# Two-sequence conditioned encoder block with recurrent mixing, Fourier mixing and feed-forward

A Trainium2 kernel in Tile, and a series of changes to it. Each change is traced through the code, then its result is given.

The kernel runs a prompt of 512 rows and a sample of 1024 rows through a mixing part (gated recurrence beside a Fourier transform) and a feed-forward part. Work is a list of `Step` objects whose `mm`, `post`, `pre` and `loads` hooks issue matmuls, evictions, preparation and transfers, with side steps inserted by `weave` and `place`. The weights of a `Unit` arrive in `raw` tiles (3 slots) and are split into an F32R `hi` and a remainder `lo` in `hl` tiles (4 slots), and products are formed in three passes. Activations share 40 `big` slots, and PSUM is used as 4 `ps` tiles of two banks each. In `pq_steps`, sums and differences of mirrored rows meet the folded weights of `wxb`, and `dft_steps` then takes cosine and sine columns from the result.

## The inputs

The reference program's inputs, by name, type and shape:

~~~text
x_prompt: float32 [1, 512, 1024]
x_sample: float32 [1, 1024, 1024]
c_prompt: float32 [1, 1024]
c_sample: float32 [1, 1024]
w_ada: float32 [1, 1024, 6144]
b_ada: float32 [1, 6144]
g_pre_mix: float32 [1, 1024]
w_in: float32 [1, 1024, 4608]
conv_w: float32 [1, 4, 1024]
conv_b: float32 [1, 1024]
w_lru_a: float32 [1, 2, 8, 128, 128]
b_lru_a: float32 [1, 2, 1024]
w_lru_x: float32 [1, 2, 8, 128, 128]
b_lru_x: float32 [1, 2, 1024]
lru_lambda: float32 [1, 2, 1024]
w_a_out: float32 [1, 1024, 1024]
w_b_out: float32 [1, 512, 1024]
w_o: float32 [1, 1024, 1024]
g_post_mix: float32 [1, 1024]
g_pre_ffn: float32 [1, 1024]
w_up: float32 [1, 1024, 5632]
ffn_conv_w: float32 [1, 3, 5632]
ffn_conv_b: float32 [1, 5632]
w_down: float32 [1, 2816, 1024]
g_post_ffn: float32 [1, 1024]
~~~

## The kernel

This version passes the check below. Parts that the changes do not touch are left out, as marked.

~~~python
import math
from contextlib import ExitStack
import numpy as np
import concourse.bass as bass
import concourse.tile as tile
from concourse import mybir
from concourse._compat import with_exitstack
F32 = mybir.dt.float32
F32R = mybir.dt.float32r
AF = mybir.ActivationFunctionType
ALU = mybir.AluOpType
PSUM = bass.MemoryType.PSUM
DRAM = bass.MemoryType.DRAM
D = 1024
KT = D // 128
HEADS = 8
DFF = 2816
FT = DFF // 128
GRP = 4
NPQ = 512
NCOS = 260
HALF = 258
WIDE = 1032
EPS = 1e-6
BIG_BUFS = 40
RAW_BUFS = 3
HL_BUFS = 4
AHEAD = 3
PAIR_AHEAD = 2
LOAD_AHEAD = 5
V_CONVW = 0
V_CONVB = 32
V_BLRU = 40
V_LAM = 72
V_GPM = 88
V_GOM = 96
V_GPF = 104
V_GOF = 112
V_BADA = 120
V_FW = 168
V_FB = 300
V_C = 344
V_END = 360
class Seq:
    def __init__(self, name, idx, n, x, y):
        self.name, self.idx, self.n, self.x, self.y = name, idx, n, x, y
        self.nf = 1024 // n
        self.tt = n // 128
        self.chunks = n // 512
        self.groups = KT // self.nf
        self.pq_tiles = self.tt // 2
class Unit:
    def __init__(self, src, cols, mix=False, on_act=False, whole=True):
        self.src, self.cols, self.mix, self.on_act, self.whole = src, cols, mix, on_act, whole
        self.raw = self.hi = self.lo = None
class Step:
    def __init__(self, mm=None, post=None, unit=None, pre=None, loads=()):
        self.mm, self.post, self.unit, self.pre, self.loads = mm, post, unit, pre, loads
class Enc:
    def __init__(self, ctx, tc, a, outs):
        self.tc, self.nc, self.a = tc, tc.nc, a
        self.const = ctx.enter_context(tc.tile_pool(name="const", bufs=1))
        self.sb = ctx.enter_context(tc.tile_pool(name="sb", bufs=1))
        self.psp = ctx.enter_context(tc.tile_pool(name="psp", bufs=4, space=PSUM))
        self.dr = ctx.enter_context(tc.tile_pool(name="dr", bufs=1, space=DRAM))
        self.uid = 0
        self.late = []
        self.grow = {}
        self.cvec = {}
        self.now = 0
        self.p = Seq("p", 0, 512, a["x_prompt"], outs[0])
        self.s = Seq("s", 1, 1024, a["x_sample"], outs[1])
    def nm(self, s):
        self.uid += 1
        return f"{s}{self.uid}"
    def big(self, shape, dtype=F32, name="b"):
        return self.sb.tile(shape, dtype, tag="big", bufs=BIG_BUFS, name=self.nm(name))
    def small(self, cols=1):
        return self.sb.tile([128, cols], F32, tag="small", bufs=32, name=self.nm("sm"))
    def ps(self, shape):
        return self.psp.tile(shape, F32, tag="ps", bufs=4, name=self.nm("ps"))
    def dram(self, shape, name):
        return self.dr.tile(shape, F32, tag=name, name=name)
    def split(self, hi, lo, src, act=False, keep=None):
        nc = self.nc
        if act:
            nc.scalar.activation(out=hi, in_=src, func=AF.Copy)
        else:
            nc.vector.tensor_copy(hi, src)
        nc.vector.tensor_tensor(out=lo, in0=src[:, 0:keep], in1=hi[:, 0:keep].bitcast(F32), op=ALU.subtract)
    def split_all(self, pairs):
        nc = self.nc
        for out, src in pairs:
            nc.scalar.activation(out=out[:, 0, :], in_=src, func=AF.Copy)
        for out, src in pairs:
            nc.vector.tensor_tensor(out=out[:, 1, :], in0=src, in1=out[:, 0, :].bitcast(F32), op=ALU.subtract)
    def load_unit(self, u):
        u.raw = self.sb.tile([128, u.cols], F32, tag="raw", bufs=RAW_BUFS, name=self.nm("raw"))
        self.nc.sync.dma_start(out=u.raw, in_=u.src)
    def prep_unit(self, u):
        hl = self.sb.tile([128, 2, u.cols], F32R, tag="hl", bufs=HL_BUFS, name=self.nm("hl"))
        u.hi, u.lo = hl[:, 0, :], hl[:, 1, :]
        src = u.raw
        if u.mix:
            nc = self.nc
            src = self.big([128, u.cols], name="wb")
            ab = u.raw[:, 0:512].rearrange("p (s c) -> p s c", s=2)
            nc.vector.tensor_tensor(out=src[:, 0:256], in0=ab[:, 0, :], in1=ab[:, 1, :], op=ALU.add)
            nc.vector.tensor_tensor(out=src[:, 256:512], in0=ab[:, 1, :], in1=ab[:, 0, :], op=ALU.subtract)
            nc.vector.tensor_copy(src[:, 512:640], u.raw[:, 512:640])
        if u.mix:
            self.split(u.hi, u.lo[:, 0:512], src, keep=512)
            nc.vector.tensor_tensor(
                out=u.hi[64:96, 512:640], in0=src[64:96, 512:640], in1=u.hi[64:96, 512:640].bitcast(F32), op=ALU.subtract)
            return
        self.split(u.hi, u.lo, src, act=u.on_act)
    def defer(self, fn, d):
        self.late.append((self.now + d, fn))
    def begin(self, steps):
        self.steps = steps
        self.units = [s for s in steps if s.unit is not None or s.pre is not None]
        self.ld = self.pp = self.rl = 0
    def load_to(self, k):
        while self.ld < min(len(self.units), k):
            if self.units[self.ld].unit is not None:
                self.load_unit(self.units[self.ld].unit)
            self.ld += 1
    def prep_to(self, k):
        while self.pp < min(len(self.units), k):
            self.load_to(self.pp + 1)
            u = self.units[self.pp]
            if u.pre is not None:
                u.pre()
            if u.unit is not None and u.unit.whole:
                self.prep_unit(u.unit)
            self.pp += 1
            self.load_to(self.pp + RAW_BUFS)
    def emit(self):
        pos = 0
        for i, s in enumerate(self.steps):
            while self.rl < min(len(self.steps), i + LOAD_AHEAD + 1):
                for f in self.steps[self.rl].loads:
                    f()
# ... lines 144 to 164 left out
    def mmul(self, *args, **kw):
        self.nc.tensor.matmul(*args, **kw)
    def trans(self, *args):
        self.nc.tensor.transpose(*args)
    def passes(self, u, xh, xl):
        return ((u.hi, xh), (u.hi, xl), (u.lo, xh))
    def fm_mm(self, outs, u, col0, xh, xl, first=True, last=True):
        nk = len(xh)
        for k in range(nk):
# ... lines 174 to 178 left out
    def km_mm(self, outs, lhs, u, nk, ncol, first, last):
        for j in range(nk):
            for o, out in enumerate(outs):
                lh, ll = lhs(j, o)
                w = slice(j * ncol, (j + 1) * ncol)
                for q, (l, r) in enumerate(((lh, u.hi), (lh, u.lo), (ll, u.hi))):
                    self.mmul(
                        out, lhsT=l, rhs=r[:, w],
                        start=(first and j == 0 and q == 0), stop=(last and j == nk - 1 and q == 2))
    def fm_chunks(self, sq, ps, f):
        cols = [slice(c * 512, (c + 1) * 512) for c in range(sq.chunks)]
        return [(ps[:, f, c], c) for c in cols]
    def fm_steps(self, sq, table, tiles, xh, xl, post, on_act=False):
        box = {}
        steps = []
        for f, m in enumerate(tiles):
            u = Unit(table[m], KT * 128, on_act=on_act)
            def mm(u=u, f=f):
                if f == 0:
                    box["ps"] = self.ps([128, sq.nf, sq.n])
                self.fm_mm(self.fm_chunks(sq, box["ps"], f), u, 0, xh(), xl())
            steps.append(Step(mm=mm, unit=u))
        steps[-1].post = lambda: post(box.pop("ps"))
        return steps
    def setup(self):
        nc, a = self.nc, self.a
        self.hrow = {q.name: self.dram([KT, 128, q.n], "hrow" + q.name) for q in (self.p, self.s)}
        self.wxb = self.dram([KT, 128, NPQ], "wxb")
        self.ident = self.const.tile([128, 128], F32, name="ident")
        self.fold = self.const.tile([128, 128], F32, name="fold")
        self.vec = self.const.tile([128, V_END], F32, name="vec")
        self.ones = self.const.tile([128, 128], F32, name="ones")
        self.odd = self.const.tile([1, HALF], F32R, name="odd")
        self.mhalf = self.const.tile([128, 1], F32, name="mhalf")
        self.halfb = self.const.tile([128, 32], F32, name="halfb")
        self.k2 = self.const.tile([128, 16], F32, name="k2")
        self.nk4 = self.const.tile([128, 16], F32, name="nk4")
        self.mod = self.const.tile([128, 6, 2, 8], F32, name="mod")
        self.gs = self.const.tile([128, 2, 2, 8], F32, name="gs")
        self.gtg = self.const.tile([128, 2, 2, 8], F32, name="gtg")
        self.cact = self.const.tile([128, 8, 16, 2], F32, name="cact")
# ... lines 220 to 255 left out
    def cond_step(self):
        nc = self.nc
        raw = []
        def ld():
            for s in range(2):
                raw.append(self.big([128, 1024], name="c"))
                nc.sync.dma_start(out=raw[s], in_=self.a["c"][s:s + 1, :].to_broadcast([128, 1024]))
        def post():
            for s in range(2):
                t = self.cvec[s] = self.big([128, 1024], name="cs")
                nc.scalar.activation(out=t, in_=raw[s], func=AF.Tanh, scale=0.5)
                nc.vector.scalar_tensor_tensor(out=t, in0=t, scalar=1.0, in1=raw[s], op0=ALU.add, op1=ALU.mult)
            raw.clear()
        return Step(loads=[ld], post=post)
    def ada_steps(self, job):
        nc = self.nc
        box = {}
        def ld(k):
            def f():
                box[k] = self.big([128, 1024], name="ada")
                nc.sync.dma_start(out=box[k], in_=self.a["w_adaT"][job - 2, k])
            return f
        def dot(k, s):
            def f():
                w = box.pop(k) if s else box[k]
                out = w if s else self.big([128, 1024], name="adap")
                nc.vector.scalar_tensor_tensor(
                    out=out, in0=w, scalar=0.5, in1=self.cvec[s], op0=ALU.mult, op1=ALU.mult,
                    accum_out=self.mod[:, job, s, k:k + 1])
            return f
        def out():
            bias = self.vec[:, V_BADA + job * 8:V_BADA + job * 8 + 8]
            sub, kind = divmod(job, 3)
            for s in range(2):
                m = self.mod[:, job, s, :]
                nc.vector.tensor_tensor(out=m, in0=m, in1=bias, op=ALU.add)
            for s in range(2):
                m = self.mod[:, job, s, :]
                if kind == 1:
                    nc.vector.scalar_tensor_tensor(
                        out=self.gs[:, sub, s, :], in0=m, scalar=1.0, in1=self.vec[:, V_GPF:V_GPF + 8],
                        op0=ALU.add, op1=ALU.mult)
                if kind == 2:
                    g = self.vec[:, (V_GOM, V_GOF)[sub]:(V_GOM, V_GOF)[sub] + 8]
                    nc.vector.tensor_tensor(out=self.gtg[:, sub, s, :], in0=m, in1=g, op=ALU.mult)
        steps = [Step(loads=[] if s else [ld(k)], post=dot(k, s)) for k in range(8) for s in range(2)]
        steps += [Step(post=out)]
        if job % 3 == 2:
            steps += [Step(), Step(), Step(), Step(mm=lambda: self.gate_rows(job // 3))]
        return steps
    def gate_rows(self, sub):
# ... lines 307 to 309 left out
        sb = self.sb.tile([16, 128], F32, tag="gaterow", bufs=1, name=self.nm("gr"))
        nc.vector.tensor_copy(sb, ps)
        self.grow[sub] = self.dram([16, 128], f"grow{sub}")
        self.defer(lambda: nc.sync.dma_start(out=self.grow[sub], in_=sb), 1)
    def gate_steps(self, sq, sub, box):
        def ld():
            box["gate"] = self.big([128, 1024], name="gate")
            src = self.grow[sub].rearrange("(s k) c -> s (k c)", s=2)[sq.idx:sq.idx + 1, :]
            self.nc.sync.dma_start(out=box["gate"], in_=src.to_broadcast([128, 1024]))
        return [Step(post=ld)]
    def fold_loads(self):
        nc = self.nc
        nc.sync.dma_start(out=self.fold, in_=self.a["fold"])
        tiles = []
        for g in range(4):
            tiles.append(self.big([128, 1024], name="wxbt"))
            nc.sync.dma_start(out=tiles[g], in_=self.a["wxbT"][g])
        return tiles
    def fold_in(self, tiles, out, ks):
        nc = self.nc
        for k in ks:
            ps = self.ps([128, 2, 512])
            v = ps[:, 0, :].rearrange("p (g c) -> p g c", g=4)
            for g in range(4):
                self.mmul(
                    v[:, g, :], lhsT=tiles[g][:, k * 128:(k + 1) * 128], rhs=self.fold,
                    start=True, stop=True)
            w = self.big([128, NPQ], name="wxf")
            nc.scalar.activation(
                out=w[:, 0:252].rearrange("p (g c) -> p g c", g=4), in_=v[:, :, 0:63], func=AF.Copy)
            nc.scalar.activation(
                out=w[:, 260:512].rearrange("p (g c) -> p g c", g=4), in_=v[:, :, 65:128], func=AF.Copy)
            nc.vector.tensor_copy(w[:, 252:260].rearrange("p (a g) -> p g a", a=2), v[:, :, 63:65])
            out.append(w)
    def norm_rows(self, x, later):
        nc = self.nc
        ss = self.small()
        rs = self.small()
        xn = self.big([128, 1024], name="xn")
        nc.scalar.activation(out=xn, in_=x, func=AF.Square, accum_out=ss)
        self.rstd(rs, ss)
        def scale():
            if later:
                nc.scalar.activation(out=xn, in_=x, func=AF.Copy, scale=rs[:, 0:1])
            else:
                nc.vector.tensor_scalar(out=xn, in0=x, scalar1=rs[:, 0:1], scalar2=None, op0=ALU.mult)
        if later:
            self.defer(scale, 1)
        else:
            scale()
        return xn
# ... lines 361 to 365 left out
    def h_steps(self, sq, src, sub, box, quads=False):
        nc = self.nc
        xn = []
        box["hi"], box["lo"] = [], []
        rows = []
        def ld(t):
            def f():
                x = self.big([128, 1024], name="x")
                nc.sync.dma_start(out=x, in_=src[t * 128:(t + 1) * 128, :])
                rows.append(x)
            return f
        def norm(t):
            return lambda: xn.append(self.norm_rows(rows[t], True))
        def tr(g):
            def f():
                ps = self.ps([128, sq.nf, sq.n])
                for i in range(sq.nf):
                    k = g * sq.nf + i
                    for t in range(sq.tt):
                        self.trans(
                            ps[:, i, t * 128:(t + 1) * 128], xn[t][:, k * 128:(k + 1) * 128], self.ident)
                n = sq.n
                h = self.big([128, sq.nf, n], name="h")
                for i in range(sq.nf):
                    k = g * sq.nf + i
                    nc.scalar.activation(
                        out=h[:, i, 0:n], in_=ps[:, i, :], func=AF.Identity,
                        scale=self.gs[:, sub, sq.idx, k:k + 1], bias=self.mod[:, 3 * sub, sq.idx, k:k + 1])
                if quads:
                    blocks(h)
                    return
                hi = self.big([128, sq.nf, n], F32R, name="hh")
                lo = self.big([128, sq.nf, n], F32R, name="hl")
                self.split(hi, lo, h)
                for i in range(sq.nf):
                    box["hi"].append(hi[:, i, :])
                    box["lo"].append(lo[:, i, :])
                if sub == 0:
                    self.defer(lambda: nc.sync.dma_start(
                        out=self.hrow[sq.name][g * sq.nf:(g + 1) * sq.nf].rearrange("k p n -> p k n"), in_=h), 1)
            def blocks(h):
                for c in range(2):
                    t = self.big([128, 2, 512], F32R, name="hx")
                    self.split(t[:, 0, :], t[:, 1, :], h[:, 0, c * 512:(c + 1) * 512])
                    box.setdefault((g // 4, c), []).append(t)
            return f
        a = [Step(loads=[ld(t)], post=norm(t)) for t in range(sq.tt)]
        b = [Step(mm=tr(g)) for g in range(sq.groups)]
        return a, b
    def lead_in(self, sq, src, jobs, hb, sizes):
        nc, a = self.nc, self.a
        hb["hi"], hb["lo"] = [], []
        x, xn, ada, w, ps, tr, sb = [], [], {}, {}, {}, {}, {}
        parts = [(sum(sizes[:i]), nk) for i, nk in enumerate(sizes)]
        def load(q):
# ... lines 421 to 429 left out
            for j, (nm, g, _) in enumerate(jobs):
                t = w[q, j] = self.big([128, sq.nf, nk * 128], name="lw")
                nc.sync.dma_start(
                    out=t, in_=a[nm][g * sq.nf:(g + 1) * sq.nf, :, cols].rearrange("m p c -> p m c"))
        def split_w(q, j, wait=False):
            cols = sq.nf * parts[q][1] * 128
            u = Unit(None, cols)
# ... lines 437 to 445 left out
        def ada_mm(q):
# ... lines 447 to 460 left out
            sb[q] = self.sb.tile([32 * ng, n], F32, tag="adasb", bufs=1, name=self.nm("adasb"))
            nc.vector.tensor_copy(sb[q], acc)
        def ada_out(q):
# ... lines 464 to 471 left out
            for s in (sq.idx, 1 - sq.idx):
# ... lines 473 to 480 left out
                nc.vector.scalar_tensor_tensor(
                    out=self.gs[:, 0, s, k0:k0 + nk], in0=self.mod[:, 1, s, k0:k0 + nk], scalar=1.0,
                    in1=self.vec[:, V_GPM + k0:V_GPM + k0 + nk], op0=ALU.add, op1=ALU.mult)
        def turn(q, i):
            k0, nk = parts[q]
            nk = min(2, nk - i)
            tr[q, i] = self.ps([128, nk, 512])
            for f in range(nk):
                k = k0 + i + f
                for t in range(4):
                    self.trans(tr[q, i][:, f, t * 128:(t + 1) * 128], xn[t][:, k * 128:(k + 1) * 128], self.ident)
        def modulate(q, i, then=None):
            k0, nk = parts[q]
            nk = min(2, nk - i)
            h = self.big([128, nk, 512], name="h")
            hi = self.big([128, nk, 512], F32R, name="hh")
            lo = self.big([128, nk, 512], F32R, name="hl")
            t = tr.pop((q, i))
            for f in range(nk):
                k = k0 + i + f
                nc.scalar.activation(
                    out=h[:, f, :], in_=t[:, f, :], func=AF.Identity,
                    scale=self.gs[:, 0, sq.idx, k:k + 1], bias=self.mod[:, 0, sq.idx, k:k + 1])
            for f in range(nk):
                self.split(hi[:, f, :], lo[:, f, :], h[:, f, :])
                hb["hi"].append(hi[:, f, :])
                hb["lo"].append(lo[:, f, :])
                if f == 0 and then is not None:
                    then()
            nc.sync.dma_start(
                out=self.hrow[sq.name][k0 + i:k0 + i + nk].rearrange("k p n -> p k n"), in_=h)
        taps = self.fold_loads()
        for t in range(4):
            x.append(self.big([128, 1024], name="x"))
            nc.sync.dma_start(out=x[t], in_=src[t * 128:(t + 1) * 128, :])
        load(0)
        self.setup_vec()
        load(1)
        wxf = []
        for t in range(4):
            xn.append(self.norm_rows(x[t], False))
            self.fold_in(taps, wxf, range(2 * t, 2 * t + 2))
        del x
        turn(0, 0)
        ada_mm(0)
        ada_out(0)
        low = split_w(0, 0, wait=True)
        modulate(0, 0, low)
        split_w(0, 1)
# ... lines 530 to 582 left out
    def lru_step(self, sq, g, box, hs):
# ... lines 584 to 587 left out
        th = {}
        def mm():
            xc, hi, lo = box[g]
            for d in range(2):
# ... lines 592 to 639 left out
        def post():
            self.defer(s1, 0)
            self.defer(s2, 1)
            self.defer(s3, 1)
        return Step(mm=mm, post=post, unit=u)
    def spill_post(self, dst):
        def post(ps):
            t = self.big(list(ps.shape), name="sg")
            self.nc.scalar.activation(out=t, in_=ps, func=AF.Tanh, scale=0.5)
            self.defer(lambda: self.nc.sync.dma_start(out=dst, in_=t.rearrange("p f n -> p (f n)")), 1)
        return post
    def mix_heads(self, sq, hb, hs, sig, lead=0):
        xh, xl = (lambda: hb["hi"]), (lambda: hb["lo"])
        xc = {}
        def tiles(g):
            return range(g * sq.nf, (g + 1) * sq.nf)
        def proj(nm, g, post):
            return self.fm_steps(sq, self.a[nm], tiles(g), xh, xl, post, on_act=sq.nf == 1)
        fill = [(nm, g, self.spill_post(sig[w, g])) for g in range(sq.groups) for w, nm in enumerate(("w_ga", "w_gb"))]
        jobs = []
        for g in range(sq.groups):
            jobs.append(("w_xa", g, lambda ps, g=g: self.conv_a(sq, ps, g, xc)))
            jobs.append(fill.pop(0))
            if g:
                jobs += [g - 1, fill.pop(0)]
        jobs += fill[:1] + [sq.groups - 1] + fill[1:]
        steps = []
        for j in jobs[lead:]:
            if isinstance(j, int):
                steps.append(self.lru_step(sq, j, xc, hs))
            else:
                steps += proj(*j)
        return jobs[:lead], steps
    def ya_steps(self, sq, hb, hs, yb):
        nc = self.nc
        steps = []
        yb["hi"], yb["lo"] = [], []
        def post(ps, g):
            gl = self.big([128, sq.nf, sq.n], name="gl")
            nc.scalar.activation(out=gl, in_=ps, func=AF.Gelu_apprx_tanh)
            nc.vector.scalar_tensor_tensor(out=gl, in0=hs[g], scalar=0.5, in1=gl, op0=ALU.mult, op1=ALU.mult)
            hs.pop(g)
            hi = self.big([128, sq.nf, sq.n], F32R, name="yh")
            lo = self.big([128, sq.nf, sq.n], F32R, name="yl")
            self.split(hi, lo, gl, act=True)
            for f in range(sq.nf):
                yb["hi"].append(hi[:, f, :])
                yb["lo"].append(lo[:, f, :])
        for g in range(sq.groups):
            tiles = range(g * sq.nf, (g + 1) * sq.nf)
            steps += self.fm_steps(sq, self.a["w_ya"], tiles, lambda: hb["hi"], lambda: hb["lo"],
                                   lambda ps, g=g: post(ps, g), on_act=True)
        steps[-1].post, last = None, steps[-1].post
        def done():
            last()
            hb.clear()
        steps[-1].post = done
        return steps
    def pair_up(self, sq, h, eo):
        nc = self.nc
        n, m = sq.n, sq.n // 2
        for x in h:
            nc.vector.tensor_copy(x[:, :, n:n + 1], x[:, :, m:m + 1])
            t = self.big([128, sq.nf, 2, m], name="eo")
            back = x[:, :, n:m:-1]
            nc.vector.tensor_tensor(out=t[:, :, 0, :], in0=x[:, :, 0:m], in1=back, op=ALU.add)
            nc.vector.tensor_tensor(out=t[:, :, 1, :], in0=x[:, :, 0:m], in1=back, op=ALU.subtract)
            hi = self.big([128, sq.nf, 2, m], F32R, name="eh")
            lo = self.big([128, sq.nf, 2, m], F32R, name="el")
            self.split(hi, lo, t, act=True)
            eo += [(hi[:, i], lo[:, i]) for i in range(sq.nf)]
    @staticmethod
    def both(a, b):
        def f():
            if a is not None:
                a()
            b()
        return f
    def pq_steps(self, sq, pq, before):
        nc = self.nc
        steps = []
        n, nt = sq.n, sq.pq_tiles
        box, eo = {}, []
        parts = (slice(0, NCOS), slice(NCOS, NPQ))
        rows = {}
        def ld(j):
            def f():
                rows[j] = []
                for i in range(2 // sq.nf):
                    k = 2 * j + i
                    x = self.big([128, sq.nf, n + 2], name="hr")
                    nc.sync.dma_start(
                        out=x[:, :, 0:n], in_=self.hrow[sq.name][k:k + sq.nf].rearrange("k p n -> p k n"))
                    rows[j].append(x)
            return f
        def pair(j):
            return lambda: self.pair_up(sq, rows.pop(j), eo)
        for j in range(KT // 2):
            u = Unit(self.wxb[2 * j:2 * j + 2].rearrange("k p c -> p k c"), 2 * NPQ, on_act=True)
            def mm(u=u, j=j):
                if j == 0:
                    box["ps"] = [self.ps([128, 2, 512]) for _ in range(nt // 2 + 1)]
                    box["out"] = [box["ps"][t // 2][:, t % 2, :] for t in range(nt)]
                    box["row"] = box["ps"][-1][0:1, 0, 0:NCOS]
                for i in range(2):
                    k = 2 * j + i
                    hi, lo = eo.pop(0)
                    wh, wl = u.hi[:, i * NPQ:(i + 1) * NPQ], u.lo[:, i * NPQ:(i + 1) * NPQ]
                    end = k == KT - 1
                    for t in range(nt):
                        for c, cols in enumerate(parts):
                            x = slice(t * 128, (t + 1) * 128)
                            for q, (l, r) in enumerate(((hi, wh), (hi, wl), (lo, wh))):
                                self.mmul(
                                    box["out"][t][:, cols], lhsT=l[:, c, x], rhs=r[:, cols],
                                    start=(k == 0 and c == 0 and q == 0), stop=(end and c == 1 and q == 2),
                                    skip_group_check=True)
                    for q, (l, r) in enumerate(((hi, wh), (hi, wl), (lo, wh))):
                        self.mmul(box["row"], lhsT=l[:, 1, 0:1], rhs=r[:, 0:NCOS],
                                  start=(k == 0 and q == 0), stop=(end and q == 2))
            def post():
                for t in range(nt):
                    pq[t] = self.big([128, 2, NPQ], F32R, name="pq")
                self.split_all([(pq[t], box["out"][t]) for t in range(nt)])
                r = self.big([1, NCOS], name="row")
                nc.scalar.activation(out=r, in_=box["row"], func=AF.Copy, scale=0.5 / math.sqrt(n))
                pq["row"] = self.big([1, 2, NCOS], F32R, name="rowhl")
                self.split(pq["row"][:, 0, :], pq["row"][:, 1, :], r)
                box.clear()
            steps.append(Step(mm=mm, unit=u, post=post if j == KT // 2 - 1 else None))
        for j in range(KT // 2):
            st = (before + steps)[len(before) - PAIR_AHEAD + j]
            st.post = self.both(st.post, pair(j))
            st = (before + steps)[len(before) - PAIR_AHEAD - 1 + j]
            st.post = self.both(st.post, ld(j))
        return steps
    def dft_steps(self, sq, pq, z):
        nc = self.nc
        steps = []
        nch = sq.n // 512
        nk = sq.pq_tiles
        parts = (("cos", ((0, 128), (128, 256), (132, 260))), ("sin", ((260, 388), (388, 512))))
        for c in range(nch):
            for name, cols in parts:
                box = {}
                u = Unit(self.a[f"{name}_{sq.name}"][c], nk * HALF)
                def mm(u=u, name=name, cols=cols, box=box):
                    box["ps"] = [self.ps([128, 2, 512]) for _ in range((len(cols) + 1) // 2)]
                    outs = [box["ps"][o // 2][0:b - a, o % 2, 0:HALF] for o, (a, b) in enumerate(cols)]
# ... lines 789 to 821 left out
    def merge_steps(self, sq, yb, z, sig, mg):
# ... lines 823 to 827 left out
        for g in range(sq.groups):
            box = {}
            def ld(w, g=g, box=box):
                def f():
                    box[w] = self.big([128, nf, n], name="sg")
                    nc.sync.dma_start(out=box[w].rearrange("p f n -> p (f n)"), in_=sig[w, g])
                return f
# ... lines 835 to 900 left out
    def rows_steps(self, sq, table, act, gate, src, dst, last=False, fsrc=None):
# ... lines 902 to 904 left out
        for t0 in range(0, sq.tt, 4):
            rows, sums, xres = {}, {}, {}
            for half in range(2):
                box, held = {}, []
                for ku in range(nku):
                    u = Unit(table[half, ku], 1024, on_act=True)
                    hold = {}
                    def pre(ku=ku, hold=hold, t0=t0):
                        hi = self.big([128, 2, 512], F32R, name="ah")
                        lo = self.big([128, 2, 512], F32R, name="al")
# ... lines 915 to 920 left out
                        hold["x"] = (hi, lo)
                    def mm(u=u, ku=ku, hold=hold, box=box):
                        if ku == 0:
                            box["ps"] = [self.ps([128, 2, 512]) for _ in range(2)]
# ... lines 925 to 932 left out
                            def f():
                                act[k] = self.big([128, 1, 1024], name="fq")
                                nc.sync.dma_start(out=act[k][:, 0, :], in_=fsrc[k])
# ... lines 936 to 939 left out
                            def f():
                                xres[o] = self.big([128, 1024], name="xr")
                                nc.sync.dma_start(out=xres[o], in_=src[(t0 + o) * 128:(t0 + o + 1) * 128, :])
                            return f
                        loads = [ldx(o) for o in range(4)]
                    def evict(os, half=half, box=box, rows=rows, sums=sums):
                        for o in os:
# ... lines 947 to 950 left out
                            junk = self.sb.tile([128, 512], F32, tag="junk", bufs=1, name=self.nm("junk"))
# ... lines 952 to 956 left out
                        for o in os:
                            p = box["ps"][o // 2][:, o % 2, :]
                            cols = slice(half * 512, (half + 1) * 512)
                            nc.vector.tensor_tensor(
                                out=rows[o][:, cols], in0=p, in1=gate["gate"][:, cols], op=ALU.mult)
                    def finish(o, rows=rows, sums=sums, xres=xres, t0=t0, split=False):
                        rs = self.small()
                        nc.gpsimd.tensor_tensor(out=rs, in0=sums[o][:, 1:2], in1=self.mhalf, op=ALU.pow)
# ... lines 965 to 972 left out
                    def post(half=half, evict=evict, finish=finish):
                        evict((0, 1))
                        evict((2, 3))
                        if half == 1:
                            for o in range(4):
                                self.defer(finish(o), o // 2 + 1)
                    if last and t0 == sq.tt - 4 and half == 1 and ku >= nku - 2:
                        held.append((u, hold))
                        if ku == nku - 1:
                            def mm(box=box, held=held, evict=evict, finish=finish):
                                outs = [box["ps"][o // 2][:, o % 2, :] for o in range(4)]
                                for o in (0, 2, 1, 3):
# ... lines 985 to 997 left out
        return steps
    def quad_sums(self, hb):
        nc = self.nc
        steps = []
        for j in range(KT // 2):
# ... lines 1003 to 1009 left out
            def sums(box=box):
# ... lines 1011 to 1019 left out
                for key, t in (("t1", t1), ("t3", t3), ("t2", t2), ("t4", t4)):
                    box[key] = t
            def parts(keys, box=box):
                def f():
                    for key in keys:
                        x = self.big([128, 2, 512], F32R, name="hx")
                        self.split(x[:, 0, :], x[:, 1, :], box[key], act=True)
                        hb.setdefault(key, []).append(x)
                return f
            def both(join=join, sums=sums):
                join()
                sums()
            steps += [Step(post=both), Step(post=parts(("t1", "t2", "t3", "t4")))]
        return steps
    def up_quads(self, sq, hb, dst, plain):
# ... lines 1035 to 1040 left out
                def f():
                    box[key] = self.big([128, 1024], name="cf")
                    nc.scalar.activation(
                        out=box[key], in_=c, func=AF.Identity, scale=self.vec[:, V_FW + 3 * m + 1:V_FW + 3 * m + 2],
                        bias=self.vec[:, V_FB + m:V_FB + m + 1])
                return f
            def tap(c, m, key, t):
                def f():
                    o, i = (slice(1, 1024), slice(0, 1023)) if t == 0 else (slice(0, 1023), slice(1, 1024))
                    nc.vector.scalar_tensor_tensor(
                        out=box[key][:, o], in0=c[:, i], scalar=self.vec[:, V_FW + 3 * m + t:V_FW + 3 * m + t + 1],
                        in1=box[key][:, o], op0=ALU.mult, op1=ALU.add)
# ... lines 1053 to 1086 left out
        for g in range(plain, FT):
            ua, ub = (Unit(table[m], KT * 128, whole=False) for m in (FT + g, g))
            b, w = {}, {}
            def part(i, src, w=w):
                if ring["n"] % 2 == 0:
                    ring["t"] = self.sb.tile([128, 2, 1024], F32R, tag="hl", bufs=HL_BUFS, name=self.nm("wq"))
# ... lines 1093 to 1097 left out
                self.defer(lambda: nc.vector.tensor_tensor(out=lo, in0=src, in1=hi.bitcast(F32), op=ALU.subtract), 0)
            def pre(i, ua=ua, ub=ub, b=b, part=part):
                a1, a2 = (slice(0, 512), slice(512, 1024))
                def add(key, x, y, op):
# ... lines 1102 to 1107 left out
                def f():
                    if i == 0:
                        part(i, ua.raw[:, a1])
                    if i == 1:
                        add("s1", ub.raw[:, a1], ub.raw[:, a2], ALU.add)
                        part(i, add("s2", b["s1"], ua.raw[:, a1], ALU.subtract))
                    if i == 2:
                        part(i, b["s1"])
                    if i == 3:
                        part(i, add("s3", ua.raw[:, a1], ub.raw[:, a1], ALU.subtract))
                    if i == 4:
                        part(i, ua.raw[:, a2])
                    if i == 5:
                        part(i, add("s4", ua.raw[:, a2], b["s2"], ALU.subtract))
                    if i == 6:
                        part(i, ub.raw[:, a2])
                return f
            def mm(i, x, ps, half, b=b, w=w):
                def f():
                    if i in (0, 2):
                        b[ps] = self.ps([128, 2, 512])
                    hi, lo = w.pop(i)
                    for j in range(KT // 2):
                        for q, (l, r) in enumerate(((hi, 0), (hi, 1), (lo, 0))):
                            self.mmul(
                                b[ps][:, half, :], lhsT=l[:, j * 128:(j + 1) * 128], rhs=hb[x][j][:, r, :],
                                start=(i < 4 and j == 0 and q == 0), stop=(i in (1, 4, 5, 6) and j == KT // 2 - 1 and q == 2), skip_group_check=True)
                return f
            def post(i, b=b, g=g):
                def f():
                    if i == 1:
                        b["v"] = self.big([128, 2, 512], name="vq")
                        v = b["v"][:, 0, :]
                        nc.scalar.activation(out=v, in_=b["p"][:, 0, :], func=AF.Copy)
                        nc.vector.tensor_tensor(out=v, in0=b["p"][:, 1, :], in1=v, op=ALU.add)
                    if i == 3:
                        b["a"], b["b"] = (self.big([128, 1024], name="cq") for _ in range(2))
                        nc.vector.tensor_tensor(out=b["v"][:, 1, :], in0=b["q"][:, 1, :], in1=b["v"][:, 0, :], op=ALU.add)
                        nc.vector.tensor_tensor(out=b["b"][:, 512:1024], in0=b["q"][:, 0, :], in1=b["v"][:, 1, :], op=ALU.add)
                    if i == 4:
                        nc.scalar.activation(out=b["a"][:, 0:512], in_=b["p"][:, 0, :], func=AF.Copy)
                    if i == 6:
                        nc.vector.tensor_tensor(out=b["a"][:, 512:1024], in0=b["q"][:, 0, :], in1=b["v"][:, 0, :], op=ALU.add)
                        b["fin"], rest = finish(g, b["a"], b["b"])[::-1]
                        for fn, d in rest:
                            self.defer(fn, d)
                        nc.vector.tensor_tensor(out=b["b"][:, 0:512], in0=b["q"][:, 1, :], in1=b["v"][:, 0, :], op=ALU.add)
                        for fn, d in b.pop("fin"):
                            self.defer(fn, d)
                        b.clear()
                return f
# ... lines 1159 to 1171 left out
    def conv_f(self, sq, ps, base):
# ... lines 1173 to 1189 left out
        return acc
    def up_steps(self, sq, hb, fo):
        nc = self.nc
        steps = []
# ... lines 1194 to 1213 left out
        return steps
def weave(main, side, at, stride):
    out = []
    side = list(side)
    for i, s in enumerate(main):
        if i >= at and (i - at) % stride == 0 and side:
            out.append(side.pop(0))
        out.append(s)
    return out + side
def place(main, side, at):
    out = []
    side = list(side)
    at = sorted(at)
    for i, s in enumerate(main):
        while at and at[0] <= i and side:
            at.pop(0)
            out.append(side.pop(0))
        out.append(s)
    return out + side
@with_exitstack
def encoder(ctx: ExitStack, tc: tile.TileContext, a, outs):
# ... lines 1235 to 1240 left out
    with tc.manual_schedule():
        e.setup()
        h1 = {"p": {}, "s": {}}
        h2 = {"p": {}, "s": {}}
        hs = {q: {} for q in "ps"}
        yb = {q: {} for q in "ps"}
        pq = {q: {} for q in "ps"}
        z = {q: {} for q in "ps"}
        mg = {q: {} for q in "ps"}
        gate = {(q, i): {} for q in "ps" for i in range(2)}
        fo = {q: {} for q in "ps"}
        def mix(q, heads):
            out = heads
            out += e.pq_steps(q, pq[q.name], heads)
            out += e.ya_steps(q, h1[q.name], hs[q.name], yb[q.name])
            out += e.dft_steps(q, pq[q.name], z[q.name])
            return out
        first, heads = e.mix_heads(p, h1["p"], hs["p"], sig["p"], lead=3)
        side = [e.cond_step()] + e.ada_steps(2) + [Step(), Step()] + e.gate_steps(p, 0, gate["p", 0])
        steps = mix(p, heads)
        ya = len(steps) - 10
        sa, sbt = e.h_steps(s, a["x_sample"], 0, h1["s"])
        steps += weave(e.merge_steps(p, yb["p"], z["p"], sig["p"], mg["p"]), sa, 1, 1)
        steps = place(steps, side, [ya - 10] + [ya + i // 2 for i in range(16)] + [ya + 10] + [ya + 22] * 9)
        steps += weave(e.rows_steps(p, a["w_o"], mg["p"], gate["p", 0], a["x_prompt"], x2["p"]), sbt, 0, 1)
        _, heads = e.mix_heads(s, h1["s"], hs["s"], sig["s"])
        steps += place(mix(s, heads), e.ada_steps(3) + e.ada_steps(4), [*range(28), *range(36, 46)])
        pa, pbt = e.h_steps(p, x2["p"], 1, h2["p"])
        steps += weave(e.merge_steps(s, yb["s"], z["s"], sig["s"], mg["s"]),
                       e.gate_steps(s, 0, gate["s", 0]) + pa, 8, 1)
        steps += weave(e.rows_steps(s, a["w_o"], mg["s"], gate["s", 0], a["x_sample"], x2["s"]), pbt, 4, 2)
        steps += weave(e.up_steps(p, h2["p"], fo["p"]),
                       e.ada_steps(5) + [Step()] * 2 + e.gate_steps(p, 1, gate["p", 1]), 2, 1)
        sa, sbt = e.h_steps(s, x2["s"], 1, h2["s"], quads=True)
        steps += weave(e.rows_steps(p, a["w_down"], fo["p"], gate["p", 1], x2["p"], outs[0]),
                       sa + sbt, 0, 1)
        fs = e.dram([FT, 128, 1024], "fs")
        steps += place(e.up_quads(s, h2["s"], fs, 3), e.quad_sums(h2["s"]), [0, 1, 2, 2, 3, 3, 4, 4])
        steps += weave(e.rows_steps(s, a["w_down"], fo["s"], gate["s", 1], x2["s"], outs[1], last=True, fsrc=fs),
                       e.gate_steps(s, 1, gate["s", 1]), 4, 1)
# ... lines 1281 to 1364 left out
def kernel(**inputs):
# ... lines 1366 to 1369 left out
    for name, v in layouts(inputs).items():
        arrays[f"in_{name}_dram"] = v
        a[name] = nc.dram_tensor(f"in_{name}_dram", v.shape, mybir.dt.from_np(v.dtype), kind="ExternalInput").ap()
    outs = [nc.dram_tensor(f"out_{i}_dram", (n, D), F32, kind="ExternalOutput").ap() for i, n in enumerate((512, 1024))]
# ... lines 1374 to 1379 left out
~~~

## The check

Each version is built for the chip and then run in the instruction-level simulator with its race detector on. The run must end, and the outputs must be finite and agree with the reference within bounds. A version can fail by a data race (a PSUM bank conflict among them), a semaphore race, a deadlock, NaN or inf, wrong values, a read of memory that it has not written, or a refusal by the build. The simulator fills memory that was never written with NaN and refuses most reads of bytes that still belong to an earlier tile. Tile gives a tile its slot at its first write; tiles of one tag take their slots in the order in which the code first writes them, while other ready work may be reordered; a deadlock over slots is found when the kernel is built.

## Change 1, to the kernel above

~~~diff
--- before.py
+++ after.py
@@ -17,16 +17,17 @@
 DFF = 2816
 FT = DFF // 128
 GRP = 4
-NPQ = 512
+NPQ = 516
 NCOS = 260
 HALF = 258
 WIDE = 1032
 EPS = 1e-6
 BIG_BUFS = 40
 RAW_BUFS = 3
+DMA_LO = True
 HL_BUFS = 4
 AHEAD = 3
-PAIR_AHEAD = 2
+PAIR_AHEAD = 3
 LOAD_AHEAD = 5
 V_CONVW = 0
 V_CONVB = 32
@@ -50,7 +51,8 @@
         self.groups = KT // self.nf
         self.pq_tiles = self.tt // 2
 class Unit:
-    def __init__(self, src, cols, mix=False, on_act=False, whole=True):
+    def __init__(self, src, cols, mix=False, on_act=False, whole=True, dma=False):
+        self.dma = dma
         self.src, self.cols, self.mix, self.on_act, self.whole = src, cols, mix, on_act, whole
         self.raw = self.hi = self.lo = None
 class Step:
@@ -95,9 +97,18 @@
         for out, src in pairs:
             nc.vector.tensor_tensor(out=out[:, 1, :], in0=src, in1=out[:, 0, :].bitcast(F32), op=ALU.subtract)
     def load_unit(self, u):
+        if u.dma:
+            hl = self.sb.tile([128, 2, u.cols], F32R, tag="hl", bufs=HL_BUFS, name=self.nm("hl"))
+            u.hi, u.lo = hl[:, 0, :], hl[:, 1, :]
+            self.nc.gpsimd.dma_start(out=u.hi, in_=u.src)
+            return
         u.raw = self.sb.tile([128, u.cols], F32, tag="raw", bufs=RAW_BUFS, name=self.nm("raw"))
         self.nc.sync.dma_start(out=u.raw, in_=u.src)
     def prep_unit(self, u):
+        if u.dma:
+            self.nc.scalar.activation(out=u.lo, in_=u.hi.bitcast(F32), func=AF.Copy, scale=-1.0)
+            self.nc.gpsimd.dma_start(out=u.lo, in_=u.src, accum_op=ALU.add)
+            return
         hl = self.sb.tile([128, 2, u.cols], F32R, tag="hl", bufs=HL_BUFS, name=self.nm("hl"))
         u.hi, u.lo = hl[:, 0, :], hl[:, 1, :]
         src = u.raw
@@ -122,6 +133,9 @@
         self.ld = self.pp = self.rl = 0
     def load_to(self, k):
         while self.ld < min(len(self.units), k):
+            u = self.units[self.ld].unit
+            if u is not None and u.dma and self.ld > self.pp:
+                return
             if self.units[self.ld].unit is not None:
                 self.load_unit(self.units[self.ld].unit)
             self.ld += 1
@@ -129,6 +143,8 @@
         while self.pp < min(len(self.units), k):
             self.load_to(self.pp + 1)
             u = self.units[self.pp]
+            if u.unit is not None and u.unit.dma and self.pp + 2 > k:
+                break
             if u.pre is not None:
                 u.pre()
             if u.unit is not None and u.unit.whole:
@@ -654,7 +670,7 @@
         def tiles(g):
             return range(g * sq.nf, (g + 1) * sq.nf)
         def proj(nm, g, post):
-            return self.fm_steps(sq, self.a[nm], tiles(g), xh, xl, post, on_act=sq.nf == 1)
+            return self.fm_steps(sq, self.a[nm], tiles(g), xh, xl, post, on_act=True)
         fill = [(nm, g, self.spill_post(sig[w, g])) for g in range(sq.groups) for w, nm in enumerate(("w_ga", "w_gb"))]
         jobs = []
         for g in range(sq.groups):
@@ -663,6 +679,8 @@
             if g:
                 jobs += [g - 1, fill.pop(0)]
         jobs += fill[:1] + [sq.groups - 1] + fill[1:]
+        if lead:
+            jobs[4], jobs[5] = jobs[5], jobs[4]
         steps = []
         for j in jobs[lead:]:
             if isinstance(j, int):
@@ -720,7 +738,7 @@
         steps = []
         n, nt = sq.n, sq.pq_tiles
         box, eo = {}, []
-        parts = (slice(0, NCOS), slice(NCOS, NPQ))
+        parts = ((slice(0, NCOS), slice(0, NCOS)), (slice(NCOS, NPQ), slice(256, 512)))
         rows = {}
         def ld(j):
             def f():
@@ -747,11 +765,11 @@
                     wh, wl = u.hi[:, i * NPQ:(i + 1) * NPQ], u.lo[:, i * NPQ:(i + 1) * NPQ]
                     end = k == KT - 1
                     for t in range(nt):
-                        for c, cols in enumerate(parts):
+                        for c, (wcols, cols) in enumerate(parts):
                             x = slice(t * 128, (t + 1) * 128)
                             for q, (l, r) in enumerate(((hi, wh), (hi, wl), (lo, wh))):
                                 self.mmul(
-                                    box["out"][t][:, cols], lhsT=l[:, c, x], rhs=r[:, cols],
+                                    box["out"][t][:, cols], lhsT=l[:, c, x], rhs=r[:, wcols],
                                     start=(k == 0 and c == 0 and q == 0), stop=(end and c == 1 and q == 2),
                                     skip_group_check=True)
                     for q, (l, r) in enumerate(((hi, wh), (hi, wl), (lo, wh))):
@@ -759,7 +777,7 @@
                                   start=(k == 0 and q == 0), stop=(end and q == 2))
             def post():
                 for t in range(nt):
-                    pq[t] = self.big([128, 2, NPQ], F32R, name="pq")
+                    pq[t] = self.big([128, 2, 512], F32R, name="pq")
                 self.split_all([(pq[t], box["out"][t]) for t in range(nt)])
                 r = self.big([1, NCOS], name="row")
                 nc.scalar.activation(out=r, in_=box["row"], func=AF.Copy, scale=0.5 / math.sqrt(n))
@@ -1250,8 +1268,8 @@
         gate = {(q, i): {} for q in "ps" for i in range(2)}
         fo = {q: {} for q in "ps"}
         def mix(q, heads):
-            out = heads
-            out += e.pq_steps(q, pq[q.name], heads)
+            at = 4
+            out = heads[:at] + e.pq_steps(q, pq[q.name], heads[:at]) + heads[at:]
             out += e.ya_steps(q, h1[q.name], hs[q.name], yb[q.name])
             out += e.dft_steps(q, pq[q.name], z[q.name])
             return out
@@ -1261,10 +1279,10 @@
         ya = len(steps) - 10
         sa, sbt = e.h_steps(s, a["x_sample"], 0, h1["s"])
         steps += weave(e.merge_steps(p, yb["p"], z["p"], sig["p"], mg["p"]), sa, 1, 1)
-        steps = place(steps, side, [ya - 10] + [ya + i // 2 for i in range(16)] + [ya + 10] + [ya + 22] * 9)
+        steps = place(steps, side, [ya - 10] + [ya - 4 + i for i in range(16)] + [ya + 13] + [ya + 22] * 9)
         steps += weave(e.rows_steps(p, a["w_o"], mg["p"], gate["p", 0], a["x_prompt"], x2["p"]), sbt, 0, 1)
         _, heads = e.mix_heads(s, h1["s"], hs["s"], sig["s"])
-        steps += place(mix(s, heads), e.ada_steps(3) + e.ada_steps(4), [*range(28), *range(36, 46)])
+        steps += place(mix(s, heads), e.ada_steps(3) + e.ada_steps(4), [0, *range(8, 37), *range(36, 46)])
         pa, pbt = e.h_steps(p, x2["p"], 1, h2["p"])
         steps += weave(e.merge_steps(s, yb["s"], z["s"], sig["s"], mg["s"]),
                        e.gate_steps(s, 0, gate["s", 0]) + pa, 8, 1)
~~~

The change widens NPQ to 516, sends weight columns 260:516 to output columns 256:512 in pq_steps, runs pq_steps after four head steps with re-timed side steps, and adds a dma path to Unit. Two things are to be checked: whether every column of wxb that pq_steps reads is written by fold_in in the layout parts assumes, and whether the ps slots suffice where pq_steps interrupts the heads.

`fold_in` allocates `w = self.big([128, NPQ], name="wxf")`, now 516 columns wide. Its writes are `w[:, 0:252]`, `w[:, 260:512]` and `w[:, 252:260]`, which together cover 0:512. Columns 512:516 have no writer. The consumer needs them: `self.wxb` is `[KT, 128, NPQ]`, each unit loads 2 * 516 columns, and the second entry of `parts` multiplies 260:516. Filling a 516-column row of `wxb` from a `wxf` tile reads four columns that were never written, and the check refuses that read.

A second fault lies behind it. Column 65 of `v` still sits at 260, so `parts` sends it to output column 256, while `dft_steps` takes sine from 260. That needs a loaded `wxb`, so the read of `wxf` is met first.

The `ps` slots suffice. The prompt's `heads[:4]` are two whole projections of two steps, the sample's four whole ones, and `pq_steps` takes `nt // 2 + 1` tiles, 2 or 3 of 4. The `dma` path is idle, since no printed `Unit` call sets it.

Verdict: it reads memory that it has not written, or goes out of bounds.

Result: the version read memory that it had not written, or went out of bounds.

~~~text
RuntimeError: Attempt to read data for sbuf tensor wxf37_208 (id: 54) accessed memory that's partially uninitialized
~~~

## Change 2, to the kernel above

This one passes the check and is taken as given; later changes start from it.

~~~diff
--- before.py
+++ after.py
@@ -17,7 +17,7 @@
 DFF = 2816
 FT = DFF // 128
 GRP = 4
-NPQ = 512
+NPQ = 516
 NCOS = 260
 HALF = 258
 WIDE = 1032
@@ -26,7 +26,7 @@
 RAW_BUFS = 3
 HL_BUFS = 4
 AHEAD = 3
-PAIR_AHEAD = 2
+PAIR_AHEAD = 3
 LOAD_AHEAD = 5
 V_CONVW = 0
 V_CONVB = 32
@@ -338,7 +338,8 @@
             nc.scalar.activation(
                 out=w[:, 0:252].rearrange("p (g c) -> p g c", g=4), in_=v[:, :, 0:63], func=AF.Copy)
             nc.scalar.activation(
-                out=w[:, 260:512].rearrange("p (g c) -> p g c", g=4), in_=v[:, :, 65:128], func=AF.Copy)
+                out=w[:, 264:516].rearrange("p (g c) -> p g c", g=4), in_=v[:, :, 65:128], func=AF.Copy)
+            nc.gpsimd.memset(w[:, 260:264], 0.0)
             nc.vector.tensor_copy(w[:, 252:260].rearrange("p (a g) -> p g a", a=2), v[:, :, 63:65])
             out.append(w)
     def norm_rows(self, x, later):
@@ -654,7 +655,7 @@
         def tiles(g):
             return range(g * sq.nf, (g + 1) * sq.nf)
         def proj(nm, g, post):
-            return self.fm_steps(sq, self.a[nm], tiles(g), xh, xl, post, on_act=sq.nf == 1)
+            return self.fm_steps(sq, self.a[nm], tiles(g), xh, xl, post, on_act=True)
         fill = [(nm, g, self.spill_post(sig[w, g])) for g in range(sq.groups) for w, nm in enumerate(("w_ga", "w_gb"))]
         jobs = []
         for g in range(sq.groups):
@@ -663,6 +664,8 @@
             if g:
                 jobs += [g - 1, fill.pop(0)]
         jobs += fill[:1] + [sq.groups - 1] + fill[1:]
+        if lead:
+            jobs[4], jobs[5] = jobs[5], jobs[4]
         steps = []
         for j in jobs[lead:]:
             if isinstance(j, int):
@@ -720,7 +723,7 @@
         steps = []
         n, nt = sq.n, sq.pq_tiles
         box, eo = {}, []
-        parts = (slice(0, NCOS), slice(NCOS, NPQ))
+        parts = ((slice(0, NCOS), slice(0, NCOS)), (slice(NCOS, NPQ), slice(256, 512)))
         rows = {}
         def ld(j):
             def f():
@@ -747,11 +750,11 @@
                     wh, wl = u.hi[:, i * NPQ:(i + 1) * NPQ], u.lo[:, i * NPQ:(i + 1) * NPQ]
                     end = k == KT - 1
                     for t in range(nt):
-                        for c, cols in enumerate(parts):
+                        for c, (wcols, cols) in enumerate(parts):
                             x = slice(t * 128, (t + 1) * 128)
                             for q, (l, r) in enumerate(((hi, wh), (hi, wl), (lo, wh))):
                                 self.mmul(
-                                    box["out"][t][:, cols], lhsT=l[:, c, x], rhs=r[:, cols],
+                                    box["out"][t][:, cols], lhsT=l[:, c, x], rhs=r[:, wcols],
                                     start=(k == 0 and c == 0 and q == 0), stop=(end and c == 1 and q == 2),
                                     skip_group_check=True)
                     for q, (l, r) in enumerate(((hi, wh), (hi, wl), (lo, wh))):
@@ -759,7 +762,7 @@
                                   start=(k == 0 and q == 0), stop=(end and q == 2))
             def post():
                 for t in range(nt):
-                    pq[t] = self.big([128, 2, NPQ], F32R, name="pq")
+                    pq[t] = self.big([128, 2, 512], F32R, name="pq")
                 self.split_all([(pq[t], box["out"][t]) for t in range(nt)])
                 r = self.big([1, NCOS], name="row")
                 nc.scalar.activation(out=r, in_=box["row"], func=AF.Copy, scale=0.5 / math.sqrt(n))
@@ -1250,8 +1253,8 @@
         gate = {(q, i): {} for q in "ps" for i in range(2)}
         fo = {q: {} for q in "ps"}
         def mix(q, heads):
-            out = heads
-            out += e.pq_steps(q, pq[q.name], heads)
+            at = 4
+            out = heads[:at] + e.pq_steps(q, pq[q.name], heads[:at]) + heads[at:]
             out += e.ya_steps(q, h1[q.name], hs[q.name], yb[q.name])
             out += e.dft_steps(q, pq[q.name], z[q.name])
             return out
@@ -1261,10 +1264,10 @@
         ya = len(steps) - 10
         sa, sbt = e.h_steps(s, a["x_sample"], 0, h1["s"])
         steps += weave(e.merge_steps(p, yb["p"], z["p"], sig["p"], mg["p"]), sa, 1, 1)
-        steps = place(steps, side, [ya - 10] + [ya + i // 2 for i in range(16)] + [ya + 10] + [ya + 22] * 9)
+        steps = place(steps, side, [ya - 10] + [ya - 4 + i for i in range(16)] + [ya + 13] + [ya + 22] * 9)
         steps += weave(e.rows_steps(p, a["w_o"], mg["p"], gate["p", 0], a["x_prompt"], x2["p"]), sbt, 0, 1)
         _, heads = e.mix_heads(s, h1["s"], hs["s"], sig["s"])
-        steps += place(mix(s, heads), e.ada_steps(3) + e.ada_steps(4), [*range(28), *range(36, 46)])
+        steps += place(mix(s, heads), e.ada_steps(3) + e.ada_steps(4), [0, *range(8, 37), *range(36, 46)])
         pa, pbt = e.h_steps(p, x2["p"], 1, h2["p"])
         steps += weave(e.merge_steps(s, yb["s"], z["s"], sig["s"], mg["s"]),
                        e.gate_steps(s, 0, gate["s", 0]) + pa, 8, 1)
~~~

## Change 3, on top of change 2

~~~diff
--- before.py
+++ after.py
@@ -754,7 +754,7 @@
                             x = slice(t * 128, (t + 1) * 128)
                             for q, (l, r) in enumerate(((hi, wh), (hi, wl), (lo, wh))):
                                 self.mmul(
-                                    box["out"][t][:, cols], lhsT=l[:, c, x], rhs=r[:, wcols],
+                                    box["out"][t][:, cols], lhsT=l[:, c, x], rhs=r[:, cols],
                                     start=(k == 0 and c == 0 and q == 0), stop=(end and c == 1 and q == 2),
                                     skip_group_check=True)
                     for q, (l, r) in enumerate(((hi, wh), (hi, wl), (lo, wh))):
~~~

The change makes the main matmuls of pq_steps index the weights r with cols, the output columns, in place of wcols. Two things are to be checked: whether each sine coefficient stored by fold_in reaches the column of box["out"] from which dft_steps takes it, and whether columns 256:260 of box["out"] receive only the sums that belong to the cosine part.

`fold_in` stores sine column `i` of group `g` at `264 + 63 * g + i` and zeros at 260:264. The second entry of `parts` pairs `wcols` 260:516 with `cols` 256:512, a shift of four. With `rhs=r[:, cols]` weight column c meets output column c, so each sine sum lands at `264 + 63 * g + i`. `dft_steps` takes sine from (260, 388) and (388, 512). It finds four columns of zeros first, the other sine sums four places late, and the last four missing, because weight columns 512:516 are never multiplied.

Output columns 256:260 first receive the sum half, `l[:, 0, x]`, times weights 256:260, which hold column 64 of the four groups. The second part then multiplies the difference half, `l[:, 1, x]`, by those same weights. `start` is set only for `c == 0`, so the written bits of 256:260 are set and the product is added. The "cos" range (132, 260) reads these mixed sums.

Every column is written and finite, so nothing is refused. `pq_steps` serves both sequences, and both outputs come out with wrong values.

Verdict: it gives wrong values.

Result: the version gave wrong values.

~~~text
output 0 (1, 512, 1024): relative error 2.349e-01 (under 2e-2 is asked for); farthest at (0, 74, 477): -21.444866180419922 for 34.20278549194336
output 1 (1, 1024, 1024): relative error 2.383e-01 (under 2e-2 is asked for); farthest at (0, 20, 15): 21.16336441040039 for 59.41527557373047
~~~

## Change 4, on top of change 2

~~~diff
--- before.py
+++ after.py
@@ -655,7 +655,7 @@
         def tiles(g):
             return range(g * sq.nf, (g + 1) * sq.nf)
         def proj(nm, g, post):
-            return self.fm_steps(sq, self.a[nm], tiles(g), xh, xl, post, on_act=True)
+            return self.fm_steps(sq, self.a[nm], tiles(g), xh, xl, post, on_act=sq.nf == 1)
         fill = [(nm, g, self.spill_post(sig[w, g])) for g in range(sq.groups) for w, nm in enumerate(("w_ga", "w_gb"))]
         jobs = []
         for g in range(sq.groups):
~~~

The change makes the projections in mix_heads write hi on VectorE for the prompt sequence, where nf is 2, and on ScalarE for the sample sequence. Two things are to be checked: whether hi and lo from split still sum to u.raw when VectorE writes both, and whether VectorE, in program order, never waits for an hl slot whose release needs its own later work.

With `act` False, `split` issues `nc.vector.tensor_copy(hi, src)` and then the VectorE subtract that writes `lo`. `hi` is F32R, and `lo` is taken from the stored `hi` through `.bitcast(F32)`, so it is the remainder of whatever rounding the copy made. The VectorE page of the Trainium skill says that program order alone does not make a same-engine read of fresh data safe; here the dependency of `lo` on `hi` is tracked and gets its semaphore. `passes` uses both halves, so the pair still stands for `u.raw`.

The `hl` tag has `HL_BUFS = 4` slots, and `hi` is a tile's first write. In the version it starts from, ScalarE's `hi` waits for the slot, and VectorE's `lo` waits for that `hi`. VectorE thus already stops at this point until the slot is free and `raw` has landed. The new copy stands directly before `lo` in VectorE's order, with no VectorE instruction between, and waits for the same slot and the same load. VectorE's later work is behind no wait that it was not behind already, and ScalarE sheds one, so no circle is added.

Verdict: it passes the check.

Result: the version passed the check.

## Change 5, on top of change 2

~~~diff
--- before.py
+++ after.py
@@ -26,7 +26,7 @@
 RAW_BUFS = 3
 HL_BUFS = 4
 AHEAD = 3
-PAIR_AHEAD = 3
+PAIR_AHEAD = 2
 LOAD_AHEAD = 5
 V_CONVW = 0
 V_CONVB = 32
~~~

The change lowers PAIR_AHEAD from 3 to 2, so the ld and pair hooks of pq_steps attach one step later. Two things are to be checked: whether each pair(j) finds rows[j] loaded and has filled eo before the matmuls of step j pop from it, and whether the first writes of the hr, eo, eh and el tiles, in their new order, all obtain big slots.

In `pq_steps`, `before` has 4 steps. `ld(j)` now attaches to index 4 - 2 - 1 + j = 1 + j, `pair(j)` to 2 + j, and the matmuls of j stand at 4 + j. All indices are positive, and `place` inserts steps without reordering these. `rows[j]` is filled one step before `rows.pop(j)`. Each `pair(j)` appends two entries to `eo`, from one tile for the prompt or two for the sample, and the matmuls of j pop two. Pairs 0 to j stand at least two steps ahead, so the pops find their entries in order.

For the sample, one pair makes 2 `eo`, 2 `eh` and 2 `el` tiles from 2 `hr`. When `pair(j)` writes, the matmuls of j - 2 precede it, so the `eh` and `el` tiles of two pairs are live: 8, plus 2 `eo` and 2 `hr`, 12 in all. At distance 3 three pairs were live, 16 in all. The `eh` and `el` slots to be reused are freed by matmuls that come earlier in the code, and the other `big` tiles keep their steps. Index 5, where pair 3 now falls, asks for 12 in place of 8, still under the 16 that index 4 asked for at distance 3. The prompt's pairs take half as many. The first writes therefore ask for four slots fewer at their peak and wait on nothing later than themselves.

Verdict: it passes the check.

Result: the version passed the check.
